# HGRN2 stage: in-tile score products on the tensor engine cut to the 64-step chunk blocks that are used

A Trainium2 kernel in raw Bass, reviewed for correctness before it was run.

## The reference

~~~python
import math
import jax, jax.numpy as jnp
from jax import lax
import numpy as np
D_MODEL = 1024
BATCH = 1
SEQ = 2048
DEPTH = 2
DEC_BATCH = 1
DEC_SEQ = 64
PAST_LEN = 2048
F32 = jnp.float32
CHUNK = 64
Q_BLOCK = 128
EPS = 1e-6
N_EVEN = (DEPTH + 1) // 2
N_ODD = DEPTH // 2
H_A = 4
DK_A = 128
DV_A = 128
CONV_W = 4
H_B = 8
Q_LORA = 384
KV_LORA = 256
D_NOPE = 64
D_ROPE = 32
DV_B = 64
ROPE_THETA = 10000.0
H_C = 8
DK_C = 128
DV_C = 128
W_A = H_A * DV_A
W_B = H_B * DV_B
W_C = H_C * DV_C
QKV_A = H_A * (2 * DK_A + DV_A)
IN_E_SPLITS = (QKV_A, H_A, H_A, W_A, Q_LORA, KV_LORA + D_ROPE, W_B)
IN_E = QKV_A + 2 * H_A + W_A + Q_LORA + KV_LORA + D_ROPE + W_B
IN_O = 2 * H_C * DK_C + 2 * W_C
kernel_name = 'hybrid_streaming_gdn_mla_hgrn2_step'
def split_last(x, sizes):
    return jnp.split(x, np.cumsum(sizes)[:-1].tolist(), axis=-1)
def rmsnorm(x, g):
    xf = x.astype(F32)
    y = xf * lax.rsqrt(jnp.mean(xf * xf, axis=-1, keepdims=True) + EPS)
    return (y * g.astype(F32)).astype(x.dtype)
def l2norm(x):
    xf = x.astype(F32)
    return xf * lax.rsqrt(jnp.sum(xf * xf, axis=-1, keepdims=True) + EPS)
def rope(x, pos):
    half = D_ROPE // 2
    inv = ROPE_THETA ** (-jnp.arange(half, dtype=F32) / half)
    ang = pos.astype(F32)[:, None] * inv[None, :]
    cos, sin = jnp.cos(ang)[:, None, :], jnp.sin(ang)[:, None, :]
    xf = x.astype(F32)
    x1, x2 = xf[..., :half], xf[..., half:]
    return jnp.concatenate([x1 * cos - x2 * sin, x1 * sin + x2 * cos], axis=-1).astype(x.dtype)
def causal_dwconv(x, buf, w):
    xp = jnp.concatenate([buf.astype(x.dtype), x], axis=1)
    y = lax.conv_general_dilated(xp, w[:, None, :].astype(x.dtype), window_strides=(1,), padding='VALID',
                                 dimension_numbers=('NWC', 'WIO', 'NWC'), feature_group_count=x.shape[-1])
    return y, xp[:, -(CONV_W - 1):]
def scan_chunks(chunk_fn, S0, seqs):
    T = seqs[0].shape[2]
    L = CHUNK if T % CHUNK == 0 else T
    n = T // L
    def split(a):
        return jnp.moveaxis(a.reshape(a.shape[:2] + (n, L) + a.shape[3:]), 2, 0)
    S, o = lax.scan(lambda S, xs: chunk_fn(S, *xs), S0, tuple(split(a) for a in seqs))
    o = jnp.moveaxis(o, 0, 2)
    return o.reshape(o.shape[:2] + (T,) + o.shape[4:]), S
def gdn_chunk(S, q, k, v, beta, g):
    L = q.shape[2]
    tril = jnp.tril(jnp.ones((L, L), bool))
    strict = jnp.tril(jnp.ones((L, L), bool), -1)
    gc = jnp.cumsum(g, axis=-1)
    decay = jnp.exp(jnp.where(tril, gc[..., :, None] - gc[..., None, :], -jnp.inf))
    kb = k * beta[..., None]
    M = jnp.einsum('bhid,bhjd->bhij', kb, k) * jnp.where(strict, decay, 0.0)
    rhs = jnp.concatenate([v * beta[..., None], kb * jnp.exp(gc)[..., None]], axis=-1)
    uw = lax.linalg.triangular_solve(M + jnp.eye(L, dtype=F32), rhs, left_side=True, lower=True, unit_diagonal=True)
    u, w = uw[..., :DV_A], uw[..., DV_A:]
    v_new = u - jnp.einsum('bhld,bhde->bhle', w, S)
    attn = jnp.einsum('bhid,bhjd->bhij', q, k) * decay
    o = jnp.einsum('bhld,bhde->bhle', q * jnp.exp(gc)[..., None], S) + jnp.einsum('bhij,bhje->bhie', attn, v_new)
    gl = gc[..., -1:]
    S_new = S * jnp.exp(gl)[..., None] + jnp.einsum('bhld,bhle->bhde', k * jnp.exp(gl - gc)[..., None], v_new)
    return S_new, o
def hgrn_chunk(S, q, k, i, logf):
    L = q.shape[2]
    G = jnp.cumsum(logf, axis=2)
    causal = jnp.tril(jnp.ones((L, L), bool))
    rel = jnp.exp(jnp.where(causal[None, None, :, :, None], G[:, :, :, None, :] - G[:, :, None, :, :], -jnp.inf))
    scores = jnp.einsum('bhtd,bhsd,bhtsd->bhts', q, k, rel)
    o = jnp.einsum('bhtd,bhde->bhte', q * jnp.exp(G), S) + jnp.einsum('bhts,bhse->bhte', scores, i)
    GL = G[:, :, -1:, :]
    S_new = S * jnp.exp(GL[:, :, 0, :])[..., None] + jnp.einsum('bhsd,bhse->bhde', k * jnp.exp(GL - G), i)
    return S_new, o
def chunk_causal_attention(q, k, v, q_pos, k_pos):
    B, Tq, H, Dq = q.shape
    Dv = v.shape[-1]
    scale = (D_NOPE + D_ROPE) ** -0.5
    k_chunk = k_pos // CHUNK
    def block(args):
        qb, pb = args
        s = jnp.einsum('bqhd,bkhd->bhqk', qb, k, preferred_element_type=F32) * scale
        mask = k_chunk[None, :] <= (pb // CHUNK)[:, None]
        p = jax.nn.softmax(jnp.where(mask[None, None], s, -jnp.inf), axis=-1)
        return jnp.einsum('bhqk,bkhd->bqhd', p.astype(v.dtype), v)
    if Tq > Q_BLOCK and Tq % Q_BLOCK == 0:
        nb = Tq // Q_BLOCK
        qb = q.reshape(B, nb, Q_BLOCK, H, Dq).transpose(1, 0, 2, 3, 4)
        o = lax.map(block, (qb, q_pos.reshape(nb, Q_BLOCK)))
        return o.transpose(1, 0, 2, 3, 4).reshape(B, Tq, H, Dv)
    return block((q, q_pos))
def even_mixer(h, pos, k_pos, conv_buf, s_delta, ckv_past, kr_past, w_in, conv_w, a_log, dt_bias,
               g_norm_a, g_q, w_uq, g_kv, w_ukv, w_out):
    B, T, _ = h.shape
    qkv, b_logit, a_logit, z_a, cq, ckv_kr, z_b = split_last(h @ w_in, IN_E_SPLITS)
    qkv_c, conv_new = causal_dwconv(qkv, conv_buf, conv_w)
    qa, ka, va = split_last(jax.nn.silu(qkv_c), (H_A * DK_A, H_A * DK_A, H_A * DV_A))
    qa = (l2norm(qa.reshape(B, T, H_A, DK_A)) * DK_A ** -0.5).transpose(0, 2, 1, 3)
    ka = l2norm(ka.reshape(B, T, H_A, DK_A)).transpose(0, 2, 1, 3)
    va = va.reshape(B, T, H_A, DV_A).astype(F32).transpose(0, 2, 1, 3)
    beta = jax.nn.sigmoid(b_logit.astype(F32)).transpose(0, 2, 1)
    g = (-jnp.exp(a_log.astype(F32)) * jax.nn.softplus(a_logit.astype(F32) + dt_bias.astype(F32))).transpose(0, 2, 1)
    o_a, S_new = scan_chunks(gdn_chunk, s_delta.astype(F32), (qa, ka, va, beta, g))
    o_a = rmsnorm(o_a.transpose(0, 2, 1, 3), g_norm_a).astype(h.dtype)
    o_a = (o_a * jax.nn.silu(z_a).reshape(B, T, H_A, DV_A)).reshape(B, T, W_A)
    q_b = (rmsnorm(cq, g_q) @ w_uq).reshape(B, T, H_B, D_NOPE + D_ROPE)
    q_b = jnp.concatenate([q_b[..., :D_NOPE], rope(q_b[..., D_NOPE:], pos)], axis=-1)
    c_kv = rmsnorm(ckv_kr[..., :KV_LORA], g_kv)
    k_pe = rope(ckv_kr[..., KV_LORA:][:, :, None, :], pos)[:, :, 0, :]
    ckv_all = jnp.concatenate([ckv_past.astype(h.dtype), c_kv], axis=1)
    kr_all = jnp.concatenate([kr_past.astype(h.dtype), k_pe], axis=1)
    Tk = ckv_all.shape[1]
    kv = (ckv_all @ w_ukv).reshape(B, Tk, H_B, D_NOPE + DV_B)
    k_b = jnp.concatenate([kv[..., :D_NOPE], jnp.broadcast_to(kr_all[:, :, None, :], (B, Tk, H_B, D_ROPE))], axis=-1)
    o_b = chunk_causal_attention(q_b, k_b, kv[..., D_NOPE:], pos, k_pos)
    o_b = o_b.reshape(B, T, W_B) * jax.nn.silu(z_b)
    out = jnp.concatenate([o_a, o_b], axis=-1) @ w_out
    return (out, S_new.astype(s_delta.dtype), conv_new.astype(conv_buf.dtype),
            c_kv.astype(ckv_past.dtype), k_pe.astype(kr_past.dtype))
def odd_mixer(h, s_hgrn, lb, w_in, g_norm_c, w_out):
    B, T, _ = h.shape
    q, f, i, z = split_last(h @ w_in, (H_C * DK_C, H_C * DK_C, W_C, W_C))
    fg = lb + (1.0 - lb) * jax.nn.sigmoid(f.astype(F32))
    def heads(a, d):
        return a.reshape(B, T, H_C, d).transpose(0, 2, 1, 3)
    qh = heads(jax.nn.silu(q.astype(F32)), DK_C)
    kh = heads(1.0 - fg, DK_C)
    lh = heads(jnp.log(fg), DK_C)
    ih = heads(i.astype(F32), DV_C)
    o, S_new = scan_chunks(hgrn_chunk, s_hgrn.astype(F32), (qh, kh, ih, lh))
    o = rmsnorm(o.transpose(0, 2, 1, 3), g_norm_c).astype(h.dtype)
    o = (o * jax.nn.silu(z).reshape(B, T, H_C, DV_C)).reshape(B, T, W_C)
    return o @ w_out, S_new.astype(s_hgrn.dtype)
def trunk(x, c, ckv_past, kr_past, s_delta, s_conv, s_hgrn, w_ada, b_ada, g_pre, g_post, w_in_e, conv_w,
          a_log, dt_bias, g_norm_a, g_q, w_uq, g_kv, w_ukv, w_out_e, w_in_o, lb_logits, g_norm_c, w_out_o):
    T = x.shape[1]
    past = ckv_past.shape[2]
    pos = past + jnp.arange(T, dtype=jnp.int32)
    k_pos = jnp.arange(past + T, dtype=jnp.int32)
    mod = jnp.einsum('bd,lde->lbe', jax.nn.silu(c), w_ada) + b_ada[:, None, :]
    p_lb = jax.nn.softmax(lb_logits.astype(F32), axis=0)
    lbs = jnp.cumsum(p_lb, axis=0) - p_lb[0]
    nd, nc, nk, nr, nh = [], [], [], [], []
    for l in range(DEPTH):
        shift, scale, gate = jnp.split(mod[l], 3, axis=-1)
        h = rmsnorm(x, g_pre[l]) * (1.0 + scale[:, None, :]) + shift[:, None, :]
        if l % 2 == 0:
            e = l // 2
            o, S, cb, ck, kr = even_mixer(h, pos, k_pos, s_conv[e], s_delta[e], ckv_past[e], kr_past[e],
                                          w_in_e[e], conv_w[e], a_log[e], dt_bias[e], g_norm_a[e],
                                          g_q[e], w_uq[e], g_kv[e], w_ukv[e], w_out_e[e])
            nd.append(S)
            nc.append(cb)
            nk.append(ck)
            nr.append(kr)
        else:
            j = l // 2
            o, S = odd_mixer(h, s_hgrn[j], lbs[l], w_in_o[j], g_norm_c[j], w_out_o[j])
            nh.append(S)
        x = x + gate[:, None, :] * rmsnorm(o, g_post[l])
    return (x, jnp.stack(nd), jnp.stack(nc), jnp.stack(nk), jnp.stack(nr), jnp.stack(nh))
def setup_inputs(seed: int = 0) -> dict:
    key = jax.random.key(seed)
    ks = jax.random.split(key, 32)
    D = D_MODEL
    def nrm(k, shape, s):
        return jax.random.normal(k, shape, F32) * s
    dt0 = jnp.exp(jax.random.uniform(ks[16], (N_EVEN, H_A), F32, math.log(1e-3), math.log(1e-1)))
    return {
        'x_prompt': nrm(ks[0], (BATCH, SEQ, D), 1.0),
        'x_sample': nrm(ks[1], (DEC_BATCH, DEC_SEQ, D), 1.0),
        'c_prompt': nrm(ks[2], (BATCH, D), 1.0),
        'c_sample': nrm(ks[3], (DEC_BATCH, D), 1.0),
        'cache_ckv': nrm(ks[4], (N_EVEN, DEC_BATCH, PAST_LEN, KV_LORA), 1.0),
        'cache_kr': nrm(ks[5], (N_EVEN, DEC_BATCH, PAST_LEN, D_ROPE), 1.0),
        'state_delta': nrm(ks[6], (N_EVEN, DEC_BATCH, H_A, DK_A, DV_A), 0.1),
        'state_conv': nrm(ks[7], (N_EVEN, DEC_BATCH, CONV_W - 1, QKV_A), 1.0),
        'state_hgrn': nrm(ks[8], (N_ODD, DEC_BATCH, H_C, DK_C, DV_C), 0.1),
        'w_ada': nrm(ks[9], (DEPTH, D, 3 * D), 0.5 * D ** -0.5),
        'b_ada': nrm(ks[10], (DEPTH, 3 * D), 0.01),
        'g_pre': 1.0 + nrm(ks[11], (DEPTH, D), 0.01),
        'g_post': 1.0 + nrm(ks[12], (DEPTH, D), 0.01),
        'w_in_e': nrm(ks[13], (N_EVEN, D, IN_E), D ** -0.5),
        'conv_w': nrm(ks[14], (N_EVEN, CONV_W, QKV_A), CONV_W ** -0.5),
        'a_log': jnp.log(jax.random.uniform(ks[15], (N_EVEN, H_A), F32, 1.0, 16.0)),
        'dt_bias': dt0 + jnp.log(-jnp.expm1(-dt0)),
        'g_norm_a': 1.0 + nrm(ks[17], (N_EVEN, DV_A), 0.01),
        'g_q': 1.0 + nrm(ks[18], (N_EVEN, Q_LORA), 0.01),
        'w_uq': nrm(ks[19], (N_EVEN, Q_LORA, H_B * (D_NOPE + D_ROPE)), Q_LORA ** -0.5),
        'g_kv': 1.0 + nrm(ks[20], (N_EVEN, KV_LORA), 0.01),
        'w_ukv': nrm(ks[21], (N_EVEN, KV_LORA, H_B * (D_NOPE + DV_B)), KV_LORA ** -0.5),
        'w_out_e': nrm(ks[22], (N_EVEN, W_A + W_B, D), (W_A + W_B) ** -0.5),
        'w_in_o': nrm(ks[23], (N_ODD, D, IN_O), D ** -0.5),
        'lb_logits': nrm(ks[24], (DEPTH, H_C * DK_C), 0.1),
        'g_norm_c': 1.0 + nrm(ks[25], (N_ODD, DV_C), 0.01),
        'w_out_o': nrm(ks[26], (N_ODD, W_C, D), W_C ** -0.5),
    }
def reference(x_prompt, x_sample, c_prompt, c_sample, cache_ckv, cache_kr, state_delta, state_conv, state_hgrn,
              w_ada, b_ada, g_pre, g_post, w_in_e, conv_w, a_log, dt_bias, g_norm_a, g_q, w_uq, g_kv, w_ukv,
              w_out_e, w_in_o, lb_logits, g_norm_c, w_out_o):
    Bp = x_prompt.shape[0]
    dt = x_prompt.dtype
    y_prompt, p_delta, p_conv, p_ckv, p_kr, p_hgrn = trunk(
        x_prompt, c_prompt,
        jnp.zeros((N_EVEN, Bp, 0, KV_LORA), dt), jnp.zeros((N_EVEN, Bp, 0, D_ROPE), dt),
        jnp.zeros((N_EVEN, Bp, H_A, DK_A, DV_A), dt), jnp.zeros((N_EVEN, Bp, CONV_W - 1, QKV_A), dt),
        jnp.zeros((N_ODD, Bp, H_C, DK_C, DV_C), dt),
        w_ada, b_ada, g_pre, g_post, w_in_e, conv_w, a_log, dt_bias, g_norm_a, g_q, w_uq, g_kv, w_ukv,
        w_out_e, w_in_o, lb_logits, g_norm_c, w_out_o)
    y_sample, s_delta, s_conv, s_ckv, s_kr, s_hgrn = trunk(
        x_sample, c_sample, cache_ckv, cache_kr, state_delta, state_conv, state_hgrn,
        w_ada, b_ada, g_pre, g_post, w_in_e, conv_w, a_log, dt_bias, g_norm_a, g_q, w_uq, g_kv, w_ukv,
        w_out_e, w_in_o, lb_logits, g_norm_c, w_out_o)
    return (y_prompt, y_sample, p_delta, p_conv, p_ckv, p_kr, p_hgrn, s_delta, s_conv, s_ckv, s_kr, s_hgrn)
_drawn_inputs = setup_inputs
def setup_inputs(seed=0):
    import zlib
    import numpy as np
    out = dict(_drawn_inputs(seed))
    spreads = {}
    factors = {'cache_ckv': 4.759,
     'cache_kr': 8.0,
     'state_hgrn': 33.696,
     'g_pre': 3.876,
     'g_post': 147.438,
     'g_norm_a': 200.0,
     'g_q': 48.417,
     'g_kv': 32.091,
     'g_norm_c': 200.0,
     'a_log': 2.97}
    for name, (base, spread) in spreads.items():
        noise = np.random.default_rng([zlib.crc32(name.encode()), seed]).standard_normal(out[name].shape)
        drawn = base * np.exp(spread * noise) if base else spread * noise
        out[name] = __import__('jax').numpy.asarray(drawn.astype(out[name].dtype))
    for name, factor in factors.items():
        out[name] = (out[name] * factor).astype(out[name].dtype)
    return out
~~~

## The kernel before

This version passed the check below.

Parts that the change does not touch are left out, as marked.

~~~python
from contextlib import ExitStack
import concourse.bass as bass
from concourse import mybir
F32 = mybir.dt.float32
I32 = mybir.dt.int32
ALU = mybir.AluOpType
ACT = mybir.ActivationFunctionType
AX = mybir.AxisListType.X
P = 128
D = 1024
KD = D // P
SEQ = 2048
NT = SEQ // P
TILES = NT + 1
SAMPLE = NT
DEC = 64
CH = 64
PAST = 2048
EPS = 1e-6
HA, DK = 4, 128
QKV = 3 * HA * DK
NCT = QKV // P
HB, NOPE, ROPE, DV = 8, 64, 32, 64
HQ = NOPE + ROPE
QL, KL = 384, 256
IN_E = 3240
HC = 8
IN_O = 4096
LEVELS = (1, 2, 4, 8, 16, 32)
TOK = QKV
EVEN_GROUPS = ((1536, 2048), (2048, 2440), (2440, 2728), (2728, 3240))
EVEN_PARTS = ((0, 512), (512, 1024), (1024, 1536)) + EVEN_GROUPS
RING = 5
AHEAD = 6
# ... lines 35 to 48 left out
def stage(nc, ctx):
    def sb(name, shape, dt=F32):
        return ctx.enter_context(nc.sbuf_tensor(name, shape, dt))
    def ps(name, shape=(P, 512)):
        return ctx.enter_context(nc.psum_tensor(name, list(shape), F32))
    sems = []
    def sem(name):
        sems.append(nc.alloc_semaphore(name))
# ... lines 57 to 94 left out
def ada_columns(dve, ln, keep, md, mps, l):
    cols = keep["cols"]
    b, gpre, gpost = cols[:, 16 + 24 * l:40 + 24 * l], cols[:, 64 + 8 * l:72 + 8 * l], cols[:, 80 + 8 * l:88 + 8 * l]
    for j in range(2):
        at = slice(12 * j, 12 * j + 12)
        u = dve.tensor_tensor(md[:, at, :].rearrange("p (g q) s -> p g q s", g=3),
                              mps[:, 24 * j:24 * j + 24].rearrange("p (q g s) -> p g q s", g=3, s=2),
# ... lines 102 to 114 left out
def modulation(nc, io, keep, w_even, even_in, norm):
    with ExitStack() as ctx:
# ... lines 117 to 131 left out
        block = ctx.enter_context(nc.Block())
        by_rows = lambda ap: ap.rearrange("l (k p) -> (l k) p", p=P)
        cols = keep["cols"]
        @block.sync
        def _(sp):
# ... lines 137 to 185 left out
        def _(dve):
# ... lines 187 to 189 left out
            dve.wait_ge(silu, 2)
            ln.link(dve.tensor_copy(cols[:, 16:112], vps[:, 16:112]))
            ln.link(dve.tensor_tensor(lt[:, 0, :], cols[:, 96:104], cols[:, 104:112], ALU.max))
            for l in range(2):
                t = dve.tensor_tensor(lt[:, 1 + l, :], cols[:, 96 + 8 * l:104 + 8 * l], lt[:, 0, :], ALU.subtract)
            t.then_inc(lmax, 1)
            dve.wait_ge(lexp, 1)
# ... lines 197 to 243 left out
def side_by_side(pe, left, right):
    for k in range(KD):
        first, last = (pe.matmul(dst, steps(k), weights(k), start=k == 0, stop=k == KD - 1) for dst, steps, weights in (left, right))
    return first, last
def norm_sems(sem, tag):
    S = {n: sem(f"{tag}_{n}") for n in ("x_ms", "x_rs", "xn", "xT", "hT_a", "hT_v")}
# ... lines 250 to 257 left out
def in_even(nc, io, keep, scr, w, w_in, norm):
    with ExitStack() as ctx:
# ... lines 260 to 293 left out
        STORES = 6
        OUTS = 6
        def group(t, g):
            return t * 7 + ((5, 7, 7, 5)[g] if last(t) else 4 + g)
        rows = lambda t: slice(0, DEC if last(t) else P)
        right = lambda t: slice(DEC if last(t) else 0, P)
        @block.sync
        def _(sp):
# ... lines 302 to 340 left out
        def _(pool):
            def conv_rows(dst, at, cols):
                for j in range(3):
                    pool.dma_start(dst[0, 0, j].rearrange("(c p) -> p c", p=P), xp[:, :, at + j], allow_slow_non_contiguous=True).then_inc(cols, 16)
            def step(t, p, i):
                if isinstance(t, int) and t == NT - 1:
# ... lines 347 to 444 left out
        def _(dve):
# ... lines 446 to 486 left out
            tiles_of(dve, step)
def bc(ap, n):
    return ap.unsqueeze(2).to_broadcast([ap.shape[0], ap.shape[1], n])
def over_heads(ap, h):
    return ap.unsqueeze(1).to_broadcast([ap.shape[0], h, ap.shape[1]])
def since(eng, sem, n):
    if not (isinstance(n, int) and n <= 0):
        eng.wait_ge(sem, n)
def delta(nc, io, keep, scr, wk, ck, kr, pre_in):
    H = HA
    FIRST, LAST = (0, 1, 2), (3, 4)
    with ExitStack() as ctx:
# ... lines 499 to 512 left out
        T, U = sb("d_T", [P, 2, H, P]), sb("d_U", [P, 2, H, P])
# ... lines 514 to 521 left out
        R = {n: sem("d_" + n) for n in (pe_names + " " + act_names + " " + dve_names + " r8 or ident").split()}
# ... lines 523 to 528 left out
        heads = lambda b: b[:, :].rearrange("p (h t) -> p h t", h=H)
        state = lambda ap: ap.rearrange("h d e -> d h e")
        over_tiles = lambda ap: ap.unsqueeze(1).to_broadcast([P, TILES, H])
        every = lambda ap: ap.rearrange("p t h -> p (t h)")
        valid = lambda t: 0 <= t < TILES
        STEPS = range(-3, TILES)
# ... lines 535 to 704 left out
        def _(pe):
# ... lines 706 to 747 left out
            def by_chunks(bank, h, left, right):
                for c in range(2):
                    own = slice(c * CH, (c + 1) * CH)
                    mm = pe.matmul(bank[own, h * P + c * CH:h * P + (c + 1) * CH], left[own, own], right[own, own], start=True, stop=True)
                return mm
            def X_of(x, T_of, done):
# ... lines 754 to 798 left out
            def chunk(t, c):
                lo, hi = c * CH, (c + 1) * CH
                if c:
                    pe.wait_ge(R["S"], 2 * t + 1)
# ... lines 803 to 815 left out
            def into_state(t, c):
                lo, hi = c * CH, (c + 1) * CH
                pe.wait_ge(R["vn"], 2 * t + c + 1)
                if last(t) and c:
# ... lines 820 to 878 left out
        def _(dve):
# ... lines 880 to 968 left out
            def new_values(t, c):
                lo, hi = c * CH, (c + 1) * CH
                dve.wait_ge(R["wS"], 2 * t + c + 1)
                since(dve, R["o_ps"], t)
                dve.tensor_tensor(flat(vn[lo:hi, :, :]), flat(u[lo:hi, :, :]), BS[lo:hi, :], ALU.subtract).then_inc(R["vn"], 1)
            def update(t, c):
# ... lines 975 to 977 left out
                for h in range(H):
                    v = dve.scalar_tensor_tensor(out=St[:, h, :], in0=St[:, h, :], scalar=EB[:, t % 4, h, (c + 1) * CH - 1:(c + 1) * CH],
                                                 in1=BS[:, h * P:(h + 1) * P], op0=ALU.mult, op1=ALU.add)
                v.then_inc(R["S"], 1)
# ... lines 982 to 1032 left out
def keys(nc, io, keep, scr, kT, V, wu, wu_in):
    G = 4
    tag = "kp"
    with ExitStack() as ctx:
# ... lines 1037 to 1064 left out
        N = 4
        PAIRS = HB // 2
# ... lines 1067 to 1140 left out
def attention(nc, io, keep, scr, kT, V, wu, wu_in, w_out, w_out_in):
    tag = "q"
    tiles = list(range(NT))
    PAIRS = HB // 2
    with ExitStack() as ctx:
# ... lines 1146 to 1158 left out
        PT = sb(f"{tag}_PT", [P, 2, 2, 512])
        G = sb(f"{tag}_G", [P, HB * DV])
# ... lines 1161 to 1175 left out
        class Size:
            def __init__(self, t, m, prev):
                self.m = m
                self.n = (t + 1) * P
                self.own = CH
                self.kt = -(-self.n // P)
                self.nb = -(-self.n // 512)
# ... lines 1183 to 1238 left out
        def _(pool):
            for p in range(4):
                u = pool.memset(Pr[0:CH, p, 0:NT * P].rearrange("p (t c) -> p t c", c=P)[:, :, CH:P], 0.0)
            u.then_inc(zero, 1)
        @block.tensor
# ... lines 1244 to 1345 left out
        def _(act):
# ... lines 1347 to 1358 left out
            def exp(z, h, b):
# ... lines 1360 to 1366 left out
                if own:
                    a = act.activation(Pr[CH:P, s, hi - own:hi], flat[CH:P, at + hi - own:at + hi], ACT.Exp, bias=mx[CH:P, p, 7:8],
                                       accum_out=ls[CH:P, z.m % 2, h, 5:6])
                a.then_inc(exp_r, 1)
            def exps(z, h):
# ... lines 1372 to 1377 left out
            def pair(z, j):
# ... lines 1379 to 1386 left out
                for b in range(z.ng):
                    turn(z, j, b)
                    late = b > z.mid
                    steps = (z.ng if late else z.mid + 1) - b
                    for _ in range(-(-len(left[late]) // steps)):
                        exp(nz, 2 * nj + late, left[late].pop(0))
                for b in left[1]:
# ... lines 1394 to 1409 left out
        def _(dve):
# ... lines 1411 to 1422 left out
            def maxima(z, h):
                p, at = h % 2, z.at(h)
                for b in range(z.nb):
# ... lines 1426 to 1429 left out
                    if own:
                        u = dve.tensor_reduce(mx[CH:P, p, 0:1], flat[CH:P, at + hi - own:at + hi], AX, ALU.max)
                u.then_inc(parts, 1)
                dve.wait_ge(parts, z.q0 + h + 1)
# ... lines 1434 to 1477 left out
def sampled(nc, io, keep, scr, wk, ck, kr, pre_in):
    PAIRS, N = HB // 2, PAST + DEC
    GROUPS = [(g, 4, P) for g in range(4)] + [(4, 1, DEC)]
    with ExitStack() as ctx:
# ... lines 1482 to 1492 left out
        PT = sb("sl_PT", [P, 2, 17, P])
# ... lines 1494 to 1510 left out
        width = lambda b: DEC if b == 4 else 512
        heads = lambda ap, n: ap.rearrange("p (h c) -> p h c", h=n)
        def turn_no(j, g):
            return 6 * j - (1 if j else 0) + g + (1 if j and g >= 2 else 0)
# ... lines 1515 to 1796 left out
def close_even(nc, io, keep, scr, w_ahead, ahead_in, w, w_in, norm):
    ROWS, TURN, COLS, GATE = KD + 1, KD + 2, KD + 3, KD + 4
    with ExitStack() as ctx:
# ... lines 1800 to 1866 left out
        def _(act):
            for t in range(TILES):
                p = t % 2
                act.wait_ge(mm_r, t + 1)
                if t >= 2:
                    act.wait_ge(stored[p], t // 2 * 16)
                own, right = (slice(0, DEC), slice(DEC, P)) if last(t) else (slice(0, P), slice(0, P))
                act.copy(y[own, p, 0:512], bank[2 * p][own, :])
                act.copy(y[own, p, 512:D], bank[2 * p + 1][right, :]).then_inc(y_r, 1)
# ... lines 1876 to 1929 left out
def in_odd(nc, io, keep, scr, w_ahead, ahead_in, w_rest, norm):
    with ExitStack() as ctx:
# ... lines 1932 to 1952 left out
        def _(sp):
            def load(t, p):
                sp.dma_start(xt[:, p, :], scr["x1"][t]).then_inc(S["x_in"][p], 16)
            for j in range(4):
                cols = slice(j * D, (j + 1) * D)
                for k in range(AHEAD, KD):
                    sp.dma_start(w[k][:, cols], io["w_in_o"][0, k * P:(k + 1) * P, cols]).then_inc(w_in[j], 16)
            def step(t, p, i):
                if not last(t):
# ... lines 1962 to 2059 left out
        def _(dve):
            def in_pairs(ap, e):
                return ap.rearrange("p (j e) t -> p e j t", e=2)[:, e]
            def in_time(ap, e):
                own = in_pairs(ap.rearrange("p (h t) -> p h t", t=P), e)
                return own[:, :, ::-1] if e else own
            def step(t, p, i):
# ... lines 2067 to 2085 left out
                for n in (4, 5):
                    dve.wait_ge(proj, t * 8 + n + 1)
                    rows = slice((n - 4) * DEC, (n - 3) * DEC) if last(t) else slice(0, P)
                    dve.tensor_copy(part(3, n - 4)[rows], bank[n % 4][rows, :]).then_inc(v_out, 1)
                dve.wait_ge(lf_r, t + 1)
# ... lines 2091 to 2100 left out
            dve.wait_ge(init, 1)
            dve.memset(reset[:, :, :].rearrange("p h (c t) -> p (h c) t", t=CH)[:, :, 0:1], 0.0).then_inc(init, 1)
            dve.wait_ge(init, 2)
            dve_hT(dve, 0, 0)
            tiles_of(dve, step)
def hgrn(nc, io, keep, scr):
    H = HC
    NL = len(LEVELS)
    with ExitStack() as ctx:
        sb, ps, sem = stage(nc, ctx)
        w = sb("h_w", [P, KD, D])
        rq = sb("h_rq", [P, 2, 4, H, P])
        rv, rz = sb("h_rv", [P, 2, 2, H // 2, P]), sb("h_rz", [P, 2, H, P])
        gB = sb("h_gB", [P, 2, D])
        gnT = sb("h_gnT", [P, 1])
        EG, ED = sb("h_EG", [P, H, P]), sb("h_ED", [P, 2, H])
        DL, EL, QLv = sb("h_DL", [P, 2, 2, 512]), sb("h_EL", [P, 2, 2, 512]), sb("h_QL", [P, 2, 512])
        A = sb("h_A", [P, 2, H, P])
        kdT, kd, qe = sb("h_kdT", [P, 2, H, P]), sb("h_kd", [P, H, P]), sb("h_qe", [P, 2, H, P])
# ... lines 2120 to 2128 left out
        R = {n: sem("h_" + n) for n in names}
# ... lines 2130 to 2136 left out
        flat = lambda b: b.rearrange("p h t -> p (h t)")
        state = lambda ap: ap.rearrange("h d e -> d h e")
        misc = lambda h: bank[2 + h // 4][:, h % 4 * P:(h % 4 + 1) * P]
        out_of = lambda h: bank[6 + h // 4][:, h % 4 * P:(h % 4 + 1) * P]
        of_head = lambda ap, h: ap[:, h % 2, h // 2, :]
        def halves(ap, b):
            return ap.rearrange("p h (n a b) -> p (h n) a b", a=2, b=b)
        def parity(ap, e, b):
            return ap.rearrange("p (j e) (n a b) -> p e j n a b", e=2, a=2, b=b)[:, e]
        def steps(eng_step):
            return lambda eng: (eng_step(-1, 1, -1), eng_step(0, 0, 0), eng_step(1, 1, 0), loop(eng, eng_step))
        def loop(eng, body):
# ... lines 2149 to 2159 left out
        def _(sp):
            def load_q(t, p, ahead=0):
                sp.dma_start(rq[:, p, :, :, :], scr["qkg"][ahead:][t].rearrange("p (j h t) -> p j h t", j=4, h=H)).then_inc(q_in[p], 16)
            def load_v(t, p, ahead=0):
                sp.dma_start(rv[:, p, :, :, :], scr["iz"][ahead:][t, :, 0:D].rearrange("p (e j t) -> p e j t", e=2, t=P)).then_inc(v_in[p], 16)
# ... lines 2165 to 2174 left out
            sp.dma_start(gnT[:, :], io["g_norm_c"][0:1, :].rearrange("a p -> p a"), allow_slow_non_contiguous=True).then_inc(gn_in, 16)
            sp.dma_start(w[:, :, :], io["w_out_o"][0].rearrange("(k p) n -> p k n", p=P)).then_inc(w_in, 16)
            sp.dma_start(gB.rearrange("p c d -> p (c d)"), scr["gate"][1:2, :].to_broadcast([P, 2 * D])).then_inc(gate_in, 16)
            def step(t, p, i):
                if isinstance(t, int) and t < 0:
                    return
                if at_most(t, SAMPLE - 1):
                    since(sp, R["og"], t)
                    since(sp, kSs, t)
                    load_v(t, 1 - p, ahead=1)
                if at_most(t, SAMPLE - 2):
                    sp.wait_ge(kqs, t * NL + NL)
                    load_q(t, p, ahead=2)
                if isinstance(t, int) and t == NT - 1:
                    sp.wait_ge(Ss, NT)
                    sp.dma_start(state(io["p_hgrn"][0, 0]), St[:, :, :]).then_inc(state_out, 16)
                    sp.wait_ge(state_out, 16)
                    sp.dma_start(St[:, :, :], state(io["state_hgrn"][0, 0])).then_inc(state_in, 16)
                if last(t):
                    sp.wait_ge(Ss, NT + 1)
                    sp.dma_start(state(io["s_hgrn"][0, 0]), St[:, :, :]).then_inc(state_out, 16)
                if at_least(t, 2):
                    store_y(t - 2, p)
                if at_least(t, 1):
                    sp.dma_start(xt[:, :], scr["x1"][t - 1]).then_inc(x_in, 16)
            steps(step)(sp)
            store_y(SAMPLE - 1, 1)
            sp.dma_start(xt[:, :], scr["x1"][SAMPLE]).then_inc(x_in, 16)
            store_y(SAMPLE, 0)
            sp.wait_ge(state_out, 32)
            sp.wait_ge(stored[0], (TILES + 1) // 2 * 16)
            sp.wait_ge(stored[1], TILES // 2 * 16)
        @block.gpsimd
        def _(pool):
            def close(t, p):
                pool.wait_ge(R["ms"], t + 1)
                pool.tensor_tensor(rs[:, p:p + 1], ms[:, p, 0:1], keep["mhalf"][:, 0:1], ALU.pow).then_inc(R["rs"], 1)
            def step(t, p, i):
                if at_least(t, 0):
                    pool.wait_ge(R["os"], t + 1)
                    pool.tensor_tensor(or8[:, :], os8[:, :], keep["mhalf"][:, :], ALU.pow).then_inc(R["or"], 1)
                if at_least(t, 2):
                    close(t - 2, p)
            steps(step)(pool)
            close(SAMPLE - 1, 1)
            close(SAMPLE, 0)
        @block.scalar
        def _(act):
            def decays(u, p):
                act.wait_ge(R["tail"], u + 1)
                act.activation(flat(kdT[:, p, :, :]), flat(kdT[:, p, :, :]), ACT.Exp).then_inc(R["fin"], 1)
                since(act, R["kd2"], u)
                act.activation(flat(EG[:, :, :]), flat(rq[:, p, 2, :, :]), ACT.Exp).then_inc(R["EG"], 1)
            def level(u, p, n):
                act.wait_ge(dls, u * NL + n + 1)
                since(act, scs, u * NL + n - 1)
                if n:
                    act.activation(EL[:, n % 2, :, :], DL[:, n % 2, :, :], ACT.Exp).then_inc(els, 1)
                else:
                    rows = EL[:, 0, 0, :].rearrange("p (j n a) -> p j n a", j=H // 2, a=2)
                    for e in range(2):
                        act.copy(rows[:, :, :, e], parity(rq[:, p, 1, :, :], e, 1)[:, :, :, e, 0])
                    act.activation(EL[:, 0, 1, :], DL[:, 0, 1, :], ACT.Exp).then_inc(els, 1)
            def between_halves(u, p):
                act.wait_ge(R["l64"], u + 1)
                act.wait_ge(Ac, u * NL + 4)
                dst = A[:, p, :, CH:P].rearrange("p (j e) t -> p e j t", e=2)
                for e in range(2):
                    rows = slice(e * CH, (e + 1) * CH)
                    a = act.copy(dst[rows, e, :, :], bank[2][rows, 0:256].rearrange("p (j t) -> p j t", t=CH))
                a.then_inc(R["t64"], 1)
            def kd_rows(t):
                act.wait_ge(R["kdt"], t + 1)
                since(act, kSs, t)
                act.copy(flat(kd[:, 0:4, :]), bank[2][:, :])
                act.copy(flat(kd[:, 4:8, :]), bank[3][:, :]).then_inc(R["kd_out"], 1)
            def squares(t):
                act.wait_ge(R["o_ps"], t + 1)
                since(act, R["or"], t)
                for h in range(H):
                    a = act.activation(sqj[:, h, :], out_of(h), ACT.Square, scale=float(P) ** -0.5, accum_out=os8[:, h:h + 1])
                a.then_inc(R["sq"], 1)
            def outputs_T(t, p):
                act.wait_ge(R["ogt"], t + 1)
                act.wait_ge(gn_in, 16)
                since(act, R["mm"], 2 * t - 2)
                act.activation(flat(oT[:, p, 0:4, :]), bank[6][:, :], ACT.Copy, scale=gnT[:, 0:1])
                act.activation(flat(oT[:, p, 4:8, :]), bank[7][:, :], ACT.Copy, scale=gnT[:, 0:1]).then_inc(R["oT_out"], 1)
            def close(t, p, i, j):
                act.wait_ge(R["mm"], 2 * t + j + 1)
                if not j:
                    since(act, stored[p], i * 16)
                    since(act, R["rs"], t - 1)
                act.copy(y[:, p, j * 512:(j + 1) * 512], bank[4 + j][:, :])
                act.activation(yj[:, j, :], bank[4 + j][:, :], ACT.Square, scale=float(D) ** -0.5, accum_out=ms[:, p, j:j + 1]).then_inc(R["y"], 1)
            def step(t, p, i):
                u, pu = t + 1, 1 - p
                cur, more, more2 = at_least(t, 0), at_most(t, SAMPLE - 1), at_most(t, SAMPLE - 2)
                if more:
                    level(u, pu, 1)
                if cur:
                    kd_rows(t)
                if at_least(t, 2):
                    close(t - 2, p, i - 1, 1)
                if more:
                    level(u, pu, 2)
                if cur:
                    squares(t)
                if more:
                    level(u, pu, 3)
                    level(u, pu, 4)
                if at_least(t, 1):
                    close(t - 1, pu, i + p - 1, 0)
                if more:
                    level(u, pu, 5)
                    between_halves(u, pu)
                if cur:
                    outputs_T(t, p)
                if more2:
                    level(t + 2, p, 0)
                    decays(t + 2, p)
            level(0, 0, 0)
            decays(0, 0)
            steps(step)(act)
            close(SAMPLE - 1, 1, NT // 2 - 1, 1)
            act.wait_ge(R["mm"], 2 * SAMPLE + 2)
            act.wait_ge(stored[0], NT // 2 * 16)
            act.wait_ge(R["rs"], SAMPLE - 1)
            for j in range(2):
                act.copy(y[0:DEC, 0, j * 512:(j + 1) * 512], bank[4 + j][DEC * j:DEC * (j + 1), :]).then_inc(rest, 1)
            act.wait_ge(rest, 2)
            for j in range(2):
                act.activation(yj[0:DEC, j, :], y[0:DEC, 0, j * 512:(j + 1) * 512], ACT.Square, scale=float(D) ** -0.5,
                               accum_out=ms[0:DEC, 0, j:j + 1]).then_inc(R["y"], 1)
        @block.tensor
        def _(pe):
            ident = keep["ident"]
            pe.wait_ge(R["turn"], 1)
            pe.matmul(bank[0][:, :], IJ[:, 1, :], keep["levels"][:, 0:4, :], start=True, stop=True)
            pe.matmul(bank[1][:, 0:256], IJ[:, 1, :], keep["levels"][:, 4:6, :], start=True, stop=True).then_inc(R["turned"], 1)
            pe.wait_ge(init, 1)
            def diagonal(u, p, i):
                pe.wait_ge(q_in[p], (i + 1) * 16)
                since(pe, R["oT_out"], u - 1)
                for h in range(H):
                    mm = pe.matmul(out_of(h), rq[:, p, 1, h, :], rq[:, p, 0, h, :], start=True, stop=True)
                mm.then_inc(R["dq"], 1)
            def level(u, n):
                pe.wait_ge(kqs, u * NL + n + 1)
                since(pe, Ac, u * NL + n - 1)
                for j in range(H // 2):
                    cols = slice(j * P, (j + 1) * P)
                    mm = pe.matmul(bank[n % 2][:, cols], EL[:, n % 2, 0, cols], QLv[:, n % 2, cols], start=True, stop=True)
                mm.then_inc(scs, 1)
            def between_halves(u, p):
                pe.wait_ge(R["fin"], u + 1)
                pe.wait_ge(R["qe"], u + 1)
                since(pe, Ss, u)
                for h in range(H):
                    e = h % 2
                    mm = pe.matmul(bank[2][e * CH:(e + 1) * CH, h // 2 * CH:(h // 2 + 1) * CH], kdT[:, p, h, e * CH:(e + 1) * CH],
                                   qe[:, p, h, CH:P], start=True, stop=True)
                mm.then_inc(R["l64"], 1)
            def kd_transposes(u, p):
                pe.wait_ge(R["kd2"], u + 1)
                pe.wait_ge(R["t64"], u + 1)
                for h in range(H):
                    mm = pe.transpose(misc(h), kdT[:, p, h, :], ident[:, :])
                mm.then_inc(R["kdt"], 1)
            def output(t, p, i):
                pe.wait_ge(R["kd2"], t + 1)
                if last(t):
                    pe.wait_ge(R["oT_out"], t)
                    pe.wait_ge(state_in, 16)
                else:
                    pe.wait_ge(R["dg"], t + 2)
                    since(pe, Ss, t)
                for h in range(H):
                    mm = pe.matmul(out_of(h), qe[:, p, h, :], St[:, h, :], start=h % 4 == 0, stop=False, skip_group_check=True)
                mm.then_inc(qSs, 1)
                pe.wait_ge(v_in[p], (i + 1) * 16)
                pe.wait_ge(R["t64"], t + 1)
                pe.wait_ge(Ac, t * NL + NL)
                for h in range(H):
                    mm = pe.matmul(out_of(h), A[:, p, h, :], of_head(rv[:, p], h), start=False, stop=h % 4 == 3, skip_group_check=True)
                mm.then_inc(R["o_ps"], 1)
            def into_state(t, p):
                pe.wait_ge(R["kd_out"], t + 1)
                for h in range(H):
                    mm = pe.matmul(misc(h), kd[:, h, :], of_head(rv[:, p], h), start=True, stop=True)
                mm.then_inc(kSs, 1)
            def outputs_T(t):
                pe.wait_ge(R["og"], t + 1)
                for h in range(H):
                    mm = pe.transpose(out_of(h), o[:, h, :], ident[:, :])
                mm.then_inc(R["ogt"], 1)
            def project(t, p, j, k0, k1):
                if k0 == 0:
                    pe.wait_ge(R["oT_out"], t + 1)
                    pe.wait_ge(w_in, 16)
                    since(pe, R["y"], 2 * t + j - 1)
                for k in range(k0, k1):
                    mm = pe.matmul(bank[4 + j][:, :], oT[:, p, k, :], w[:, k, j * 512:(j + 1) * 512], start=k == 0, stop=k == KD - 1)
                if k1 == KD:
                    mm.then_inc(R["mm"], 1)
            def step(t, p, i):
                u, pu = t + 1, 1 - p
                cur, old, more, more2 = at_least(t, 0), at_least(t, 1), at_most(t, SAMPLE - 1), at_most(t, SAMPLE - 2)
                if more:
                    level(u, 0)
                if old:
                    project(t - 1, pu, 0, 0, 2)
                if cur:
                    output(t, p, i)
                if more:
                    level(u, 1)
                if cur:
                    into_state(t, p)
                if old:
                    project(t - 1, pu, 0, 2, 4)
                if more:
                    level(u, 2)
                if old:
                    project(t - 1, pu, 0, 4, 8)
                if more:
                    level(u, 3)
                    between_halves(u, pu)
                if old:
                    project(t - 1, pu, 1, 0, 3)
                if more:
                    level(u, 4)
                if cur:
                    outputs_T(t)
                if old:
                    project(t - 1, pu, 1, 3, 6)
                if more:
                    level(u, 5)
                if old:
                    project(t - 1, pu, 1, 6, 8)
                if more:
                    kd_transposes(u, pu)
                if more2:
                    diagonal(t + 2, p, i + 1)
            diagonal(0, 0, 0)
            steps(step)(pe)
            pe.wait_ge(R["oT_out"], SAMPLE + 1)
            pe.wait_ge(R["y"], 2 * SAMPLE)
            of = lambda j: (bank[4 + j][DEC * j:DEC * (j + 1), :], lambda k: oT[:, 0, k, 0:DEC], lambda k: w[:, k, j * 512:(j + 1) * 512])
            for mm in side_by_side(pe, of(0), of(1)):
                mm.then_inc(R["mm"], 1)
        @block.vector
        def _(dve):
            dve.tensor_copy(IJ[:, 0, :], keep["ident"][:, :])
            dve.tensor_copy(IJ[:, 1, :], keep["ident"][:, ::-1]).then_inc(R["turn"], 1)
            dve.memset(St[:, :, :], 0.0)
            for n, b in enumerate(LEVELS):
                dst = masks[:, n, :].rearrange("p (j e n b) -> p e j n b", e=2, j=H // 2, b=b)
                blocks = lambda m: m.rearrange("p (n a b) -> p n a b", a=2, b=b)[:, :, 1, :].unsqueeze(1).to_broadcast([P, H // 2, CH // b, b])
                dve.tensor_copy(dst[:, 0], blocks(keep["levels"][:, n, :]))
                if n == 0:
                    dve.wait_ge(R["turned"], 1)
                v = dve.tensor_copy(dst[:, 1], blocks(bank[n // 4][:, n % 4 * P:(n % 4 + 1) * P]))
            v.then_inc(init, 1)
            dve.wait_ge(init, 1)
            def differences(u, p, n, i=None):
                b = LEVELS[n]
                if n == 0:
                    dve.wait_ge(q_in[p], (i + 1) * 16)
                since(dve, els, u * NL + n - 1)
                G, Gk = rq[:, p, 2, :, :], rq[:, p, 3, :, :]
                if n:
                    rows = DL[:, n % 2, 0, :].rearrange("p (j n a b) -> p j n a b", j=H // 2, a=2, b=b)
                    for e in range(2):
                        mid = parity(G, e, b)[:, :, :, 0, b - 1:b]
                        if e:
                            mid = mid[:, :, ::-1, :]
                        dve.tensor_tensor(rows[:, :, :, e, :], mid.to_broadcast([P, H // 2, CH // b, b]), parity(Gk, e, b)[:, :, :, e, :], ALU.subtract)
                g = halves(G, b)
                dve.tensor_tensor(DL[:, n % 2, 1, :].rearrange("p (n b) -> p n b", b=b), g[:, :, 1, :],
                                  g[:, :, 0, b - 1:b].to_broadcast([P, 512 // b, b]), ALU.subtract).then_inc(dls, 1)
            def tail(u, p):
                since(dve, R["kdt"], u - 1)
                for e in range(2):
                    ends = rq[:, p, 2, :, :].rearrange("p (j e) (c t) -> p e j c t", e=2, c=2)[:, e, :, :, CH - 1:CH]
                    if e:
                        ends = ends[:, :, ::-1, :]
                    own = lambda ap: ap.rearrange("p (j e) (c t) -> p e j c t", e=2, c=2)[:, e]
                    v = dve.tensor_tensor(own(kdT[:, p, :, :]), ends.to_broadcast([P, H // 2, 2, CH]), own(rq[:, p, 3, :, :]), ALU.subtract)
                v.then_inc(R["tail"], 1)
            def diagonal(u, p):
                dve.wait_ge(R["dq"], u + 1)
                since(dve, R["o_ps"], u - 1)
                for j in range(2):
                    v = dve.tensor_tensor(flat(A[:, p, 4 * j:4 * j + 4, :]).rearrange("p (j c) -> p j c", j=2), bank[6 + j][:, :].rearrange("p (j c) -> p j c", j=2),
                                          over_heads(flat(IJ[:, :, :]), 2), ALU.mult)
                v.then_inc(R["dg"], 1)
            def grown(u, p):
                dve.wait_ge(R["EG"], u + 1)
                since(dve, qSs, u - 1)
                dve.tensor_tensor(qe[:, p, :, :], rq[:, p, 0, :, :], EG[:, :, :], ALU.mult).then_inc(R["qe"], 1)
            def over_tile(u, p):
                dve.wait_ge(R["l64"], u + 1)
                first, whole = EG[:, :, CH - 1:CH], EG[:, :, P - 1:P]
                quarters = kdT[:, p, :, :].rearrange("p (j e) (c t) -> p j (e c) t", e=2, c=2)
                if last(u):
                    dve.tensor_copy(ED[:, p, :].unsqueeze(2), first)
                    dve.memset(quarters[:, :, 1:3, :], 0.0)
                else:
                    dve.tensor_tensor(ED[:, p, :].unsqueeze(2), first, whole, ALU.mult)
                    early = quarters[:, :, 0::3, :]
                    dve.tensor_tensor(early, early, whole.rearrange("p (j e) o -> p j e o", e=2).to_broadcast([P, H // 2, 2, CH]), ALU.mult)
                dve.tensor_tensor(qe[:, p, :, CH:P], qe[:, p, :, CH:P], first.to_broadcast([P, H, CH]), ALU.mult).then_inc(R["kd2"], 1)
            def queries(u, p, n):
                b = LEVELS[n]
                dve.wait_ge(els, u * NL + n + 1)
                since(dve, scs, u * NL + n - 1)
                dve.tensor_tensor(QLv[:, n % 2, :].rearrange("p (n b) -> p n b", b=b), halves(rq[:, p, 0, :, :], b)[:, :, 1, :],
                                  EL[:, n % 2, 1, :].rearrange("p (n b) -> p n b", b=b), ALU.mult).then_inc(kqs, 1)
            def take(u, p, n):
                b = LEVELS[n]
# ... lines 2495 to 2502 left out
                dst = halves(A[:, p, :, :], b)[:, :, 1, :]
                within = lambda ap: ap.rearrange("p (n b) -> p n b", b=b)
                dve.copy_predicated(dst, within(masks[:, n, :].bitcast(I32)), within(bank[n % 2][:, :])).then_inc(Ac, 1)
            def update(t, p):
# ... lines 2507 to 2515 left out
            def gated(t, p, i):
# ... lines 2517 to 2519 left out
                for h in range(H):
                    v = dve.scalar_tensor_tensor(out=o[:, h, :], in0=out_of(h), scalar=or8[:, h:h + 1], in1=rz[:, p, h, :],
                                                 op0=ALU.mult, op1=ALU.mult)
                v.then_inc(R["og"], 1)
# ... lines 2524 to 2581 left out
            differences(0, 0, 1)
            steps(step)(dve)
            for t in (SAMPLE - 1, SAMPLE):
                mean_y(t, t % 2)
                scaled(t, t % 2)
                added(t, t % 2)
def program(nc, io):
    scr = {n: nc.dram_tensor("scr_" + n, list(s), F32, kind="Internal").ap() for n, s in (
        ("qkv", (TILES, P, NCT, P)), ("gc", (TILES * HA, P)), ("z", (TILES, P, D)), ("ba", (TILES, P, 8)), ("gate", (2, 2 * D)), ("cq", (TILES, P, QL)),
        ("oa", (TILES, P, 512)), ("ob", (TILES, P, 512)), ("x1", (TILES, P, D)), ("qkg", (TILES, P, 4 * D)), ("iz", (TILES, P, 2 * D)))}
    with ExitStack() as ctx:
        keep = {n: ctx.enter_context(nc.sbuf_tensor("k_" + n, list(s), F32)) for n, s in (
            ("ident", (P, P)), ("cums", (P, P)), ("strict", (P, P)), ("blk", (P, P)), ("low1", (P, P)),
            ("levels", (P, 6, P)), ("ones", (P, P)), ("mhalf", (P, 8)), ("lb", (P, 2, KD)),
            ("mA", (P, 2, 2, KD)), ("mB", (P, 2, 2, KD)), ("gg", (P, 2, 2, KD)), ("cols", (P, 112)), ("cw", (P, 4 * NCT)), ("scT", (P, KD, 2)))}
        even = ExitStack()
        sb, _, sem = stage(nc, even)
# ... lines 2599 to 2612 left out
        with ExitStack() as kv:
            kT = (shared.rearrange("p (h t) -> p h t", t=SEQ), kv.enter_context(nc.sbuf_tensor("kT", [P, HB // 2, SEQ], F32)))
            V = kv.enter_context(nc.sbuf_tensor("V", [P, NT, HB, DV], F32))
# ... lines 2616 to 2627 left out
INS = ("x_prompt x_sample c_prompt c_sample cache_ckv cache_kr state_delta state_conv state_hgrn w_ada b_ada g_pre g_post "
       "w_in_e conv_w a_log dt_bias g_norm_a g_q w_uq g_kv w_ukv w_out_e w_in_o lb_logits g_norm_c w_out_o").split()
OUTS = (("y_prompt", (1, SEQ, D)), ("y_sample", (1, DEC, D)), ("p_delta", (1, 1, HA, DK, DK)), ("p_conv", (1, 1, 3, QKV)),
# ... lines 2631 to 2633 left out
def constants():
    import numpy as np
    a = np.arange(P)
    same = (a[:, None] // CH) == (a[None, :] // CH)
    levels = np.zeros((P, 6, P), np.float32)
    for n, b in enumerate(LEVELS):
# ... lines 2640 to 2655 left out
def kernel(**inputs):
# ... lines 2657 to 2662 left out
    io = {n: nc.dram_tensor(n, a.shape, F32, kind="ExternalInput").ap() for n, a in arrays.items()}
    for n, s in OUTS:
        io[n] = nc.dram_tensor(n, s, F32, kind="ExternalOutput").ap()
# ... lines 2666 to 2669 left out
~~~

## The change

Apart from the block of `between_halves`, the HGRN2 stage forms the scores of a 128-step tile from a diagonal product and six levels of block products, all of which stay inside one 64-step chunk. The change has the tensor engine compute only the 64-row blocks in which key and query share a chunk, instead of the full 128 by 128 product per head or head pair. Odd heads hold their keys in reversed time, so their blocks lie on the anti-diagonal. The vector engine's masking and predicated copies, and all semaphores, stay as they were.

~~~diff
--- before.py
+++ after.py
@@ -2316,16 +2316,24 @@
             def diagonal(u, p, i):
                 pe.wait_ge(q_in[p], (i + 1) * 16)
                 since(pe, R["oT_out"], u - 1)
                 for h in range(H):
-                    mm = pe.matmul(out_of(h), rq[:, p, 1, h, :], rq[:, p, 0, h, :], start=True, stop=True)
+                    for c in range(2):
+                        rows = slice(c * CH, (c + 1) * CH)
+                        steps = slice(CH - c * CH, P - c * CH) if h % 2 else rows
+                        mm = pe.matmul(out_of(h)[rows, steps], rq[:, p, 1, h, rows], rq[:, p, 0, h, steps], start=True, stop=True)
                 mm.then_inc(R["dq"], 1)
+            def met(ap, c):
+                quarter = ap.rearrange("p (q t) -> p q t", q=4)
+                return quarter[:, 1:3, :] if c else quarter[:, 0::3, :]
             def level(u, n):
                 pe.wait_ge(kqs, u * NL + n + 1)
                 since(pe, Ac, u * NL + n - 1)
                 for j in range(H // 2):
                     cols = slice(j * P, (j + 1) * P)
-                    mm = pe.matmul(bank[n % 2][:, cols], EL[:, n % 2, 0, cols], QLv[:, n % 2, cols], start=True, stop=True)
+                    for c in range(2):
+                        rows = slice(c * CH, (c + 1) * CH)
+                        mm = pe.matmul(met(bank[n % 2][rows, cols], c), EL[:, n % 2, 0, cols][:, rows], met(QLv[:, n % 2, cols], c), start=True, stop=True)
                 mm.then_inc(scs, 1)
             def between_halves(u, p):
                 pe.wait_ge(R["fin"], u + 1)
                 pe.wait_ge(R["qe"], u + 1)
~~~

## The check

The check is the build for the chip, then a run in the instruction-level simulator with its race detector on. The run must end, and the outputs must be finite and agree with the reference within bounds. The ways it can end:

A. it passes
B. a data race: two accesses to the same memory (SBUF, PSUM or DRAM) that nothing orders, a PSUM bank conflict among them
C. a semaphore race: a wait that different increments can meet, or an increment or clear that is not ordered with a wait and can change what the wait sees
D. deadlock or hang: instructions wait on each other for ever, whether the build finds the cycle, the simulator stops, or the run times out
E. NaN or inf turns up in an output or on the way
F. wrong values: finite, but they differ from the reference by more than the check allows
G. a read of memory that was never written or still holds another tile's data, or an access out of bounds
H. the build refuses the kernel: no space, an operand or instruction that the hardware rules do not allow, or a check of the builder such as low-precision accumulation
I. the chip stops the program with an error

## The review, before the run

**Diagonal geometry (safe).** The reader multiplies by `IJ`, the identity for even heads and `ident[:, ::-1]` for odd heads.
- An even head needs rows 0–63 with steps 0–63, and rows 64–127 with steps 64–127.
- An odd head is nonzero at t = 127 − s. Rows 0–63 need steps 64–127, and rows 64–127 need steps 0–63.
- `slice(CH - c * CH, P - c * CH)` gives 64:128 for c=0 and 0:64 for c=1, so every surviving element is computed.

**Level geometry (safe).**
- `QLv` takes the `a=1` halves, so each head has 64 columns, 32 from each chunk. A pair's 128 columns form four quarters: even chunk 0, even chunk 1, odd chunk 0, odd chunk 1.
- `EL` columns are `(j n a b)` with `a` as head parity. Partition s is time s for the even head and 127 − s for the odd head.
- Partitions 0–63 therefore need quarters 0 and 3 (`0::3`), and partitions 64–127 need quarters 1 and 2 (`1:3`). This is what `met` returns.
- Masks come from `levels` and its row-reversed copy. The largest block is 2·32 = 64, so no mask bit should fall outside these quarters.

**Elements no longer written (least trust).** The DVE `diagonal` still reads all of `bank[6 + j][:, :]` and multiplies by zero off the diagonal. A NaN there would survive the product.
- From u=2 on, the skipped blocks hold the transposes of tile u−2. These are finite and were written in full on all 128 partitions.
- For u=0 and u=1 nothing in this stage has filled those blocks, so they hold what earlier stages left in the physical banks.
- The visible banks 0–7 span all of PSUM. Earlier stages ran many full tiles of projections, transposes and attention scores, so finite leftovers are very likely. Their bank lists are not shown.
- The Trainium skill's PSUM page says that `first_mm` clears bits and not data, so leftovers stay readable and finite × 0 is 0.
- Bank 1 columns 256:512 have the same gap at the first level 1, because the set-up writes only `bank[1][:, 0:256]`. There the reader is `copy_predicated`, which does not copy unmasked elements, so stale contents do not enter `A`.

**`A` afterwards (safe).** Off-diagonal elements are still 0. The levels and `between_halves` then fill the same places as before.

**Ordering (safe).**
- `dq` and `scs` still rise once per call, on the last matmul issued. Matmuls complete in program order, and the existing `between_halves` also puts one increment behind writes that alternate between partition halves.
- The reused-bank guards are unchanged: `since(pe, R["oT_out"], u - 1)`, `pe.wait_ge(R["dg"], t + 2)` and `since(pe, Ac, u * NL + n - 1)`. The first makes PE wait for ACT's reading of the last transposes, and the second holds `output` until DVE has read the next tile's diagonal.
- DVE's reads cover the same bytes as before. The older PE writes in the skipped blocks precede `dq` in the same PE stream.

**Written bits (safe).** All new matmuls are start and stop, so nothing accumulates. `output` later starts a group with a full 128-partition matmul at `h % 4 == 0`, which clears all four quadrants. Reading after another start in the bank already happened with four heads per bank.

**Build.**
- K=128, M=64 with the output at partition 0 or 64 is the shape `between_halves` already uses.
- The new output pattern is [64, 2, 32] inside one bank, and the moving operand has the same [2, 32] free shape. A multi-dimensional moving operand already occurs in the `levels` matmul.
- The step slice `0::3` already occurs in `over_tile`.
- The local `steps` in `diagonal` shadows the outer helper only inside that function, so `steps(step)(pe)` still finds the helper.

**Sample tile (safe).** Fewer products of the same operands are formed, and no new column is read.

**Numerics (safe).** Each surviving element has the same 128-term contraction.

Chances: A 0.78, B 0.02, C 0.01, D 0.01, E 0.07, F 0.02, G 0.06, H 0.02, I 0.01.

Forecast: A

## The result

The version read memory that it had not written, or went out of bounds.

~~~text
RuntimeError: Attempt to read data for psum tensor h_b6 (id: 59) accessed memory that's potentially conflicting with
  - q_t1 (line 53, 
~~~

## The repair

A later version passed the same check. Against the failing version:

~~~diff
--- before.py
+++ after.py
@@ -2305,19 +2305,22 @@
             act.wait_ge(rest, 2)
             for j in range(2):
                 act.activation(yj[0:DEC, j, :], y[0:DEC, 0, j * 512:(j + 1) * 512], ACT.Square, scale=float(D) ** -0.5,
                                accum_out=ms[0:DEC, 0, j:j + 1]).then_inc(R["y"], 1)
         @block.tensor
         def _(pe):
             ident = keep["ident"]
             pe.wait_ge(R["turn"], 1)
             pe.matmul(bank[0][:, :], IJ[:, 1, :], keep["levels"][:, 0:4, :], start=True, stop=True)
+            pe.matmul(bank[1][:, 256:512], IJ[:, 1, :], keep["levels"][:, 4:6, :], start=True, stop=True)
             pe.matmul(bank[1][:, 0:256], IJ[:, 1, :], keep["levels"][:, 4:6, :], start=True, stop=True).then_inc(R["turned"], 1)
+            for j in range(2):
+                pe.matmul(bank[6 + j][:, :], IJ[:, 1, :], keep["levels"][:, 0:4, :], start=True, stop=True)
             pe.wait_ge(init, 1)
             def diagonal(u, p, i):
                 pe.wait_ge(q_in[p], (i + 1) * 16)
                 since(pe, R["oT_out"], u - 1)
                 for h in range(H):
                     for c in range(2):
                         rows = slice(c * CH, (c + 1) * CH)
                         steps = slice(CH - c * CH, P - c * CH) if h % 2 else rows
                         mm = pe.matmul(out_of(h)[rows, steps], rq[:, p, 1, h, rows], rq[:, p, 0, h, steps], start=True, stop=True)
~~~

## Why

**The fault.** The change makes PE write half of each score block while DVE still reads all of it.

Before the change, `pe.matmul(out_of(h), rq[:, p, 1, h, :], rq[:, p, 0, h, :], ...)` wrote 128 rows by 128 columns per head. `out_of` places four heads in bank 6 and four in bank 7, so each call filled both banks completely.

After the change, each head gets two 64 by 64 matmuls into `out_of(h)[rows, steps]`. Per bank that is 4 × 2 × 4096 = 32768 of 65536 elements. For an even head the blocks rows 0–63 by steps 64–127 and rows 64–127 by steps 0–63 are skipped. For an odd head the skipped blocks are the two on the main diagonal.

DVE's `diagonal` was not changed. It multiplies `bank[6 + j][:, :]`, the whole bank, by `over_heads(flat(IJ[:, :, :]), 2)`. The zeros of `IJ` discard the skipped elements only after they have been read.

**Order of events.** PE runs `diagonal(0, 0, 0)` before its steps, and `step(-1, 1, -1)` ends in `diagonal(1, ...)`. The first full write of bank 6 in this stage is `output(0, ...)`, and it stands behind `pe.wait_ge(R["dg"], t + 2)`. DVE must therefore have finished two whole-bank reads first. At the first of them half of bank 6 has not been written by this stage. Those bytes still belong to a tensor of an earlier stage, and the simulator refuses the read: `h_b6` against `q_t1`. The attention stage uses tag `"q"`. The list of banks is left out, so taking `h_b6` as `bank[6]` rests on the name.

The printed message does not name the reading instruction. The other visible readers of bank 6 (`squares`, `gated`, `outputs_T` on ACT) come after full writes by `output` or the transposes, which leaves DVE's `diagonal`.

**The repair.** The loop `for j in range(2): pe.matmul(bank[6 + j][:, :], IJ[:, 1, :], keep["levels"][:, 0:4, :], ...)` writes all 512 columns and 128 rows of banks 6 and 7 before the first `diagonal`.
- It needs no semaphore of its own. The matmuls that lead to `dq` follow it on PE, and DVE waits on `dq`.
- The skipped blocks then hold data of this stage, the row-reversed level masks, which `IJ` multiplies to zero.
- This is a cure. The read now meets bytes the stage has defined, and the result no longer depends on leftovers. In later tiles the skipped blocks hold older products of the stage itself.

The added `pe.matmul(bank[1][:, 256:512], ...)` closes a second gap of the same kind. Set-up wrote only columns 0:256 of bank 1, and at the first level 1 the new `met` blocks leave half of columns 256:512 unwritten, 16384 elements. `copy_predicated` takes `bank[n % 2][:, :]` whole. Bank 0 had no such gap, because set-up writes `bank[0][:, :]`.

**Not involved.** The block geometry in `steps` and `met`, and the counts of `dq` and `scs`, stand unchanged in the version that passed.

**Not settled.** The run stopped at `h_b6`, so it does not show whether the bank 1 read would also be refused; a masked copy may be treated otherwise. Nor does it show what values lay in the skipped bytes. The message is cut off after its first listed tensor.

## On a chip

Probably no harm with finite leftovers: the Trainium skill's PSUM page says a `first_mm` matmul clears bits and not data, so the skipped blocks stay readable with old contents, and `IJ` multiplies them by zero. A leftover NaN or inf would come out of the product as NaN in `A`. `between_halves` on ACT later overwrites one of the two skipped blocks of each head, but the other would go into the matmuls of `output`. Nothing shown tells what the bytes held.

## The review in hindsight

The review found the cause and chose another letter. It named the unwritten blocks as the place of least trust and wrote: "For u=0 and u=1 nothing in this stage has filled those blocks, so they hold what earlier stages left in the physical banks." That sentence is the fault.

The step that went wrong came next: "finite leftovers are very likely", closed with "leftovers stay readable and finite × 0 is 0". This judged the read by the value it would bring on a chip. The check runs in a simulator that refuses this DVE read of bytes still owned by an earlier tensor, whatever they hold and although `IJ` multiplies them by zero. The review had itself concluded that the bytes were another stage's, so G followed, yet it received 0.06.

The code showed it before any run. `stage` allocates PSUM tensors per stage through `nc.psum_tensor`, PE writes 32768 of 65536 elements of bank 6, DVE reads `bank[6 + j][:, :]`, and `output(0)` cannot write before `dg` reaches 2.

The review also named the gap in bank 1 and cleared it, on the ground that `copy_predicated` "does not copy unmasked elements". Whether the checker counts those as read was not examined. The geometry, semaphore counts and build points were right.

## What to carry to other kernels

When a change makes a producer write less of a buffer, compare the bytes written with the bytes every unchanged consumer reads, on the first trip, before any later write has filled the rest. A consumer that multiplies the surplus by zero has still read it, and where the surplus still belongs to another tensor the simulator can object to the read, whatever the value. Either narrow the consumer, after checking what its output then lacks (here `diagonal` also zeroes blocks of `A`), or fill the whole buffer with finite values once in set-up, on an engine whose order or semaphore puts the fill before the producer's first write and the first read.
